# A change to a kernel

A Trainium2 kernel in Tile. Each change is traced through the code before it is run; then its result is given, and at the end why.

## The reference

~~~python
import math
import jax, jax.numpy as jnp
from jax import lax
import numpy as np
D_MODEL = 1024
BATCH = 1
SEQ = 1024
DEPTH = 1
GRID_W = 64
N_HEADS_A = 8
HEAD_DIM = 64
W_ATTN = N_HEADS_A * HEAD_DIM
WIN_H = 8
WIN_W = 16
N_BLOCKS_B = 8
BLOCK_W = 64
W_LRU = N_BLOCKS_B * BLOCK_W
CONV_W = 4
C_LRU = 8.0
SPLITS = (W_ATTN, W_ATTN, W_ATTN, W_ATTN, W_LRU, W_LRU, D_MODEL, D_MODEL)
D_IN = sum(SPLITS)
ALPHA = (2 * DEPTH) ** 0.25
BETA = (8 * DEPTH) ** -0.25
LN_EPS = 1e-5
kernel_name = "hybrid_natten_rglru_deepnorm_encoder"
def layer_norm(x, g, b):
    xf = x.astype(jnp.float32)
    mu = jnp.mean(xf, axis=-1, keepdims=True)
    var = jnp.mean(jnp.square(xf - mu), axis=-1, keepdims=True)
    y = (xf - mu) * lax.rsqrt(var + LN_EPS)
    return (y * g.astype(jnp.float32) + b.astype(jnp.float32)).astype(x.dtype)
def neighbourhood_attention(q, k, v, rpb):
    B, S, H, Dh = q.shape
    rows = S // GRID_W
    kh = min(WIN_H, rows)
    r = jnp.arange(rows)
    c = jnp.arange(GRID_W)
    rs = jnp.clip(r - kh // 2, 0, rows - kh)
    cs = jnp.clip(c - WIN_W // 2, 0, GRID_W - WIN_W)
    key_r = rs[:, None] + jnp.arange(kh)[None, :]
    key_c = cs[:, None] + jnp.arange(WIN_W)[None, :]
    dr = key_r - r[:, None] + (WIN_H - 1)
    dc = key_c - c[:, None] + (WIN_W - 1)
    n_keys = kh * WIN_W
    scale = Dh ** -0.5
    q_rows = (q * scale).reshape(B, rows, GRID_W, H, Dh).transpose(1, 0, 2, 3, 4)
    def row_fn(args):
        q_row, kr, drr = args
        idx = (kr[None, :, None] * GRID_W + key_c[:, None, :]).reshape(GRID_W, n_keys)
        k_g = k[:, idx]
        v_g = v[:, idx]
        bias = rpb[:, drr[:, None, None], dc[None, :, :]]
        bias = bias.transpose(0, 2, 1, 3).reshape(H, GRID_W, n_keys).astype(jnp.float32)
        s = jnp.einsum('bqhd,bqnhd->bhqn', q_row, k_g).astype(jnp.float32) + bias[None]
        p = jax.nn.softmax(s, axis=-1).astype(v.dtype)
        return jnp.einsum('bhqn,bqnhd->bqhd', p, v_g)
    o = lax.map(row_fn, (q_rows, key_r, dr))
    return o.transpose(1, 0, 2, 3, 4).reshape(B, S, H * Dh)
def centred_depthwise_conv(u, w, b):
    S = u.shape[1]
    left = CONV_W // 2
    up = jnp.pad(u, ((0, 0), (left, CONV_W - 1 - left), (0, 0)))
    out = sum(up[:, j:j + S] * w[j] for j in range(CONV_W))
    return out + b
def _lin_combine(e1, e2):
    a1, b1 = e1
    a2, b2 = e2
    return a1 * a2, a2 * b1 + b2
def rg_lru(x, w_gate, b_gate, lam, reverse):
    B, S, W = x.shape
    xb = x.reshape(B, S, N_BLOCKS_B, BLOCK_W)
    g = jnp.einsum('bsnd,gnde->gbsne', xb, w_gate) + b_gate[:, None, None]
    g = jax.nn.sigmoid(g.astype(jnp.float32)).reshape(2, B, S, W)
    r_gate, i_gate = g[0], g[1]
    log_a = -C_LRU * jax.nn.softplus(-lam.astype(jnp.float32)) * r_gate
    a = jnp.exp(log_a)
    mult = jnp.sqrt(-jnp.expm1(2.0 * log_a))
    first = S - 1 if reverse else 0
    pos = jnp.arange(S)[None, :, None]
    mult = jnp.where(pos == first, 1.0, mult)
    bx = mult * i_gate * x.astype(jnp.float32)
    _, h = lax.associative_scan(_lin_combine, (a, bx), axis=1, reverse=reverse)
    return h.astype(x.dtype)
def hybrid_layer(x, w_in, rpb, conv_w, conv_b, gate_w, gate_b, lam, w_ba, w_bb, b_merge, w_out, ln_g, ln_b):
    B, S, D = x.shape
    proj = x @ w_in
    offs = list(np.cumsum(SPLITS)[:-1])
    q, k, v, z_a, u, z_b, g_a, g_b = jnp.split(proj, offs, axis=-1)
    hs = (B, S, N_HEADS_A, HEAD_DIM)
    attn = neighbourhood_attention(q.reshape(hs), k.reshape(hs), v.reshape(hs), rpb)
    y_a = attn * jax.nn.silu(z_a)
    u = centred_depthwise_conv(u, conv_w, conv_b)
    h = rg_lru(u, gate_w[0], gate_b[0], lam[0], False) + rg_lru(u, gate_w[1], gate_b[1], lam[1], True)
    y_b = h * jax.nn.silu(z_b)
    m = jax.nn.sigmoid(g_a + b_merge[0]) * (y_a @ w_ba) + jax.nn.sigmoid(g_b + b_merge[1]) * (y_b @ w_bb)
    out = m @ w_out
    return layer_norm(ALPHA * x + out, ln_g, ln_b)
def setup_inputs(seed: int = 0) -> dict:
    key = jax.random.key(seed)
    ks = jax.random.split(key, 16)
    f32 = jnp.float32
    D = D_MODEL
    x = jax.random.normal(ks[0], (BATCH, SEQ, D), f32)
    emb_ln_g = 1.0 + 0.01 * jax.random.normal(ks[1], (D,), f32)
    emb_ln_b = 0.01 * jax.random.normal(ks[2], (D,), f32)
    w_in = jax.random.normal(ks[3], (DEPTH, D, D_IN), f32) * D ** -0.5
    rpb = 0.1 * jax.random.normal(ks[4], (DEPTH, N_HEADS_A, 2 * WIN_H - 1, 2 * WIN_W - 1), f32)
    conv_w = jax.random.normal(ks[5], (DEPTH, CONV_W, W_LRU), f32) * CONV_W ** -0.5
    conv_b = 0.01 * jax.random.normal(ks[6], (DEPTH, W_LRU), f32)
    lru_gate_w = jax.random.normal(ks[7], (DEPTH, 2, 2, N_BLOCKS_B, BLOCK_W, BLOCK_W), f32) * BLOCK_W ** -0.5
    lru_gate_b = 0.01 * jax.random.normal(ks[8], (DEPTH, 2, 2, N_BLOCKS_B, BLOCK_W), f32)
    a_c = jax.random.uniform(ks[9], (DEPTH, 2, W_LRU), f32, 0.9, 0.999)
    a_base = a_c ** (1.0 / C_LRU)
    lru_lambda = jnp.log(a_base) - jnp.log1p(-a_base)
    w_branch_attn = jax.random.normal(ks[10], (DEPTH, W_ATTN, D), f32) * (W_ATTN ** -0.5) * BETA
    w_branch_lru = jax.random.normal(ks[11], (DEPTH, W_LRU, D), f32) * (W_LRU ** -0.5) * BETA
    b_merge = 0.01 * jax.random.normal(ks[12], (DEPTH, 2, D), f32)
    w_out = jax.random.normal(ks[13], (DEPTH, D, D), f32) * (D ** -0.5) * BETA
    ln_g = 1.0 + 0.01 * jax.random.normal(ks[14], (DEPTH, D), f32)
    ln_b = 0.01 * jax.random.normal(ks[15], (DEPTH, D), f32)
    return {"x": x, "emb_ln_g": emb_ln_g, "emb_ln_b": emb_ln_b, "w_in": w_in, "rpb": rpb,
            "conv_w": conv_w, "conv_b": conv_b, "lru_gate_w": lru_gate_w, "lru_gate_b": lru_gate_b,
            "lru_lambda": lru_lambda, "w_branch_attn": w_branch_attn, "w_branch_lru": w_branch_lru,
            "b_merge": b_merge, "w_out": w_out, "ln_g": ln_g, "ln_b": ln_b}
def reference(x, emb_ln_g, emb_ln_b, w_in, rpb, conv_w, conv_b, lru_gate_w, lru_gate_b, lru_lambda,
              w_branch_attn, w_branch_lru, b_merge, w_out, ln_g, ln_b):
    h = layer_norm(x, emb_ln_g, emb_ln_b)
    for l in range(DEPTH):
        h = hybrid_layer(h, w_in[l], rpb[l], conv_w[l], conv_b[l], lru_gate_w[l], lru_gate_b[l],
                         lru_lambda[l], w_branch_attn[l], w_branch_lru[l], b_merge[l], w_out[l],
                         ln_g[l], ln_b[l])
    return h
_drawn_inputs = setup_inputs
def setup_inputs(seed=0):
    import zlib
    import numpy as np
    out = dict(_drawn_inputs(seed))
    spreads = {}
    factors = {'emb_ln_g': 5.257,
     'emb_ln_b': 4.091,
     'rpb': 8.0,
     'conv_b': 5.943,
     'lru_gate_b': 64.0,
     'w_branch_attn': 3.997,
     'b_merge': 35.963,
     'ln_g': 33.115,
     'ln_b': 32.956}
    for name, (base, spread) in spreads.items():
        noise = np.random.default_rng([zlib.crc32(name.encode()), seed]).standard_normal(out[name].shape)
        drawn = base * np.exp(spread * noise) if base else spread * noise
        out[name] = __import__('jax').numpy.asarray(drawn.astype(out[name].dtype))
    for name, factor in factors.items():
        out[name] = (out[name] * factor).astype(out[name].dtype)
    return out
~~~

## The kernel

This version passes the check below. Parts that the changes do not touch are left out, as marked.

~~~python
import itertools
import math
from contextlib import ExitStack
import concourse.bass as bass
import concourse.tile as tile
from concourse import mybir
from concourse._compat import with_exitstack
from concourse.masks import make_identity
F32 = mybir.dt.float32
F32R = mybir.dt.float32r
AF = mybir.ActivationFunctionType
ALU = mybir.AluOpType
P = 128
S = 1024
D = 1024
NK = D // P
H = 8
DH = 64
GR, GC = 16, 64
NT = S // P
HALF = 512
ALPHA = 2.0 ** 0.25
EPS = 1e-5
TWICE = 4.0
C_LRU = 8.0
N_PAIR = 17
WARM = 18, 4, 6
CONV_AT = (14, 31, 52, 73)
# ... lines 29 to 35 stand in the diff
BLOCKS = (1, 0, 6, 4, 3, 2, 5, 7)
SCORES = (0, 1, 2, 5, 6, 7, 3, 4)
PV_LAG = 3
FILL = (16, 20, 20, 20, 20, 20, 20, 20, 12)
BIAS_W = 7 * P
SM_CW, SM_CB, SM_GB, SM_LAM, SM_BM, SM_LN, SM_N = 0, 16, 20, 36, 44, 60, 76
HALVES = ((slice(0, 64), slice(64, P)), (slice(64, P), slice(0, 64)))
TILES = [(slice(0, GR), slice(8 * i, 8 * i + 8)) for i in range(NT)]
def near(t):
    return range(max(t - 1, 0), min(t + 2, NT))
def tiled(ap, n):
    return ap[:, n * HALF:(n + 1) * HALF].rearrange("p (j r c) -> p j r c", r=GR, c=8)
def gridded(ap, n):
    return ap.rearrange("p (r j c) -> p j r c", r=GR, c=8)[:, 4 * n:4 * n + 4]
@with_exitstack
def encoder_kernel(ctx, tc, x, xt, gb1, gb, w_qk, w_v, w_s, w_ba, w_bb, w_gate, smalls, bias, w_out, out):
    nc = tc.nc
    V, A, G, PE, SP = nc.vector, nc.scalar, nc.gpsimd, nc.tensor, nc.sync
# ... lines 54 to 58 left out
    dram = tc.alloc_tile_pool(name="dram", bufs=1, space=bass.MemoryType.DRAM)
# ... lines 60 to 65 left out
    places = itertools.chain((0, 1, 2, 3, 0, 1, 3, 0, 3, 2, 1, 3, 2, 0, 1), itertools.cycle((2, 3, 0, 1)))
# ... lines 67 to 72 left out
    h_d = dram.tile([NT, P, D], F32, name="h_d")
    v_d = dram.tile([4, P, NT, 4 * DH], F32, name="v_d")
    q_d = dram.tile([H // 2, P, 2, S], F32, name="q_d")
    k_d = dram.tile([H // 2, P, 2, S], F32, name="k_d")
    rs_d = dram.tile([H, NT, P], F32, name="rs_d")
# ... lines 78 to 89 left out
    kept = cst.tile([P, 8], F32, name="kept")
# ... lines 91 to 93 left out
    def pair(pl, shape, name, **kw):
        return [pl.tile(shape, F32R, name=f"{name}_{c}", **({**kw, "tag": kw["tag"] + c} if "tag" in kw else kw))
# ... lines 96 to 103 left out
    def mm3(o, ops, quantum=None, first=True, last=True):
        prods = [p for (lh, ll), (rh, rl) in ops for p in ((lh, rh), (ll, rh), (lh, rl))]
        for i, (a, b) in enumerate(prods):
# ... lines 107 to 110 left out
    def run(gen):
        for _ in gen:
            pass
    OPS = ("a11", "a12", "s2", "s1", "s3", "s4", "a22")
    INTO = dict(s2="a11", s3="a11", a22="a11", s4="s1")
    wpl = pool("wpl", "right")
    ln = pool("ln", "right")
    order = tc.manual_schedule(engines={V.engine, A.engine, G.engine, SP.engine})
    order.__enter__()
    v_tags = [f"w{o}{c}" for o in OPS for c in "hl"] + ["a11", "a22"]
    wv = [[wsp.tile([P, HALF], F32R, tag=t, bufs=2 if t == "a22" else 1, name=f"wv{c}{k}")
           for k, t in enumerate(v_tags[8 * c:8 * c + 8])] for c in range(2)]
# ... lines 123 to 126 left out
    zero = wsp.tile([P, P], mybir.dt.bfloat16, tag="a21", name="zero")
# ... lines 128 to 130 left out
    def qk_load(m):
        qk_s[m] = wpl.tile([P, NK, P], F32, tag="ws", bufs=1, name=f"wqk{m}_s")
        SP.dma_start(qk_s[m][:], w_qk[m])
# ... lines 134 to 136 left out
    def qk_lo(m):
        hi, lo = qk_w[m]
        lo_of(G, lo[:], qk_s.pop(m)[:], hi[:])
# ... lines 140 to 143 left out
    def load_x(i):
        xs[i] = ln.tile([P, D], F32, tag="x", bufs=5, name=f"x{i}")
        if i < 2:
            for sl in halves:
                SP.dma_start(xs[i][:, sl], x[i][:, sl])
        else:
            SP.dma_start(xs[i][:], x[i])
    def load_wv(c):
        for part in ((0,), (1,)) if c == 0 else ((0, 1),):
            k = 2 * (c % 2) + part[0]
            SP.dma_start(wvs[c // 2][:, k:k + len(part), :], w_v[c][:, part[0]:part[-1] + 1])
    def wv_hi(k):
        A.copy(wv[0][k][:], wvs[k // 4][:, k % 4, :])
    def wv_lo(k):
        lo_of(G, wv[1][k][:], wvs[k // 4][:, k % 4, :], wv[0][k][:])
    def warm_up(n):
        for _ in range(n):
            PE.matmul(clock[:, :P], zero[:], zero[:], start=True, stop=True)
    gps = [[psg.tile([P, HALF], F32, name=f"gps{z}{c}") for c in range(2)] for z in range(2)]
    halves = [slice(c * HALF, (c + 1) * HALF) for c in range(2)]
    def gb_spread(z, c):
        for k in range(4):
            r = 8 * z + 4 * c + k
            PE.transpose(gps[z][c][:, k * P:(k + 1) * P], gb_col[:, r:r + 1].to_broadcast([P, P]), ident[:])
    def gb_copy(z, c):
        A.copy(gb_t[z][c][:], gps[z][c][:])
    def ln_stats(i):
# ... lines 171 to 174 left out
        for c in range(2):
            V.bn_stats(st[:, 6 * c:6 * c + 6], xs[i][:, halves[c]])
        V.bn_aggr(mv[:], st[:].rearrange("p (c s) -> p c s", c=2))
        V.tensor_scalar(ve[:, 0:1], mv[:, 1:2], EPS, -0.5, ALU.add, ALU.mult)
    def ln_root(i):
        st, mv, sd, ve = sts[i]
        A.activation(sd, mv[:, 1:2], AF.Sqrt, bias=eps_t[:])
# ... lines 182 to 189 left out
    def ln_v(i, c):
        z, (st, mv, sd, ve), sl = xs[i], sts[i], halves[c]
# ... lines 192 to 195 left out
    def ln_scale(i):
# ... lines 197 to 199 left out
        A.activation(z[:], z[:], AF.Identity, bias=ve[:, 2:3], scale=sd)
    def ln_g(i):
        z = xs[i]
        for c in range(2):
            for w, op in enumerate((ALU.mult, ALU.add)):
                G.tensor_tensor(z[:, halves[c]], z[:, halves[c]], gb_t[w][c][:], op)
    def keep(i):
        SP.dma_start(h_d[i], xs[i][:])
    xts, bcs, bcp, both_xt = {}, {}, {}, [None]
    def load_xt(i):
# ... lines 210 to 213 left out
        SP.dma_start(xts[i], xt[i - 4])
# ... lines 215 to 217 left out
    def sts_rest(i):
        ln_rstd(i)
        st, mv, sd, ve = sts[i]
        V.tensor_scalar(kept[:, 2 * i - 8:2 * i - 7], mv[:, 0:1], -1.0, sd, ALU.mult, ALU.mult)
        V.tensor_copy(kept[:, 2 * i - 7:2 * i - 6], sd)
    def spread(i):
        bcp[i] = pst.tile([P, HALF], F32, tag="bank", name=f"bcp{i}")
        for z, col in enumerate((sts[i][1][:, 0:1], sts[i][2])):
            PE.transpose(bcp[i][:, z * P:(z + 1) * P], col.to_broadcast([P, P]), ident[:])
    def centred(i):
        bcs[i] = wsp.tile([P, 2, P], F32, tag=f"s{i - 3}", name=f"bc{i}")
        A.copy(bcs[i][:], bcp[i][:, :2 * P].rearrange("p (z t) -> p z t", z=2))
        for kk in range(2):
            t = xts[i][:, 4 * kk:4 * kk + 4, :]
            for z, op in enumerate((ALU.subtract, ALU.mult)):
                G.tensor_tensor(t, t, bcs[i][:, z:z + 1, :].to_broadcast([P, 4, P]), op)
    def affine(i):
        for k in range(NK):
            g, b = (sm[:, SM_LN + 8 * z + k:SM_LN + 8 * z + k + 1] for z in range(2))
            A.activation(xts[i][:, k, :], xts[i][:, k, :], AF.Identity, bias=b, scale=g)
# ... lines 238 to 244 left out
    def turn(i, kk):
        tp = tps[i, kk] = bank(f"tp{i}_{kk}")
# ... lines 247 to 249 left out
    def ti(i):
        return slice((i % 4) * P, (i % 4 + 1) * P)
# ... lines 252 to 260 left out
    def f(t, i):
        return t[:, :, ti(i)].bitcast(F32)
    def t_full(i):
        tag = ("a22", "a21", "a12", "a22")[i - 4]
        tt[i, 3] = wsp.tile([P, 4, P], F32, tag=tag, bufs=2 if tag == "a22" else 1, name=f"t3_{i}")[:]
# ... lines 266 to 268 left out
        u0, u1 = xts[i][:, 0:4, :], xts[i][:, 4:8, :]
        V.tensor_tensor(t1, u0, f(B11[0], i), ALU.subtract)
        V.tensor_tensor(t1, t1, f(B11[1], i), ALU.subtract)
        V.tensor_tensor(t2, u1, t1, ALU.subtract)
        V.tensor_tensor(t3, u1, u0, ALU.subtract)
# ... lines 274 to 280 left out
    def t_lo(i, *cs):
        for c in cs:
            lo_of(G, Ts[c][1][:, :, ti(i)], tt[i, c], Ts[c][0][:, :, ti(i)])
    vos, vn = {}, {}
    def v_part(i, kind, ks):
        if i not in vos:
            vos[i], vn[i] = bank(f"v{i}"), 0
        for k in ks:
            a = blocks[k // 4][i // 4][kind == "a"][:, k % 4, ti(i)]
            PE.matmul(vos[i][:], a, wv[kind == "w"][k][:], start=vn[i] == 0, stop=vn[i] == 23)
            vn[i] += 1
    outs = {}
    def v_hi(i):
        vs = outs["v", i] = ln.tile([P, H, 2, DH], F32R, tag="vs", bufs=2, name=f"vs{i}")
        A.copy(vs[:, :, 0, :], vos[i][:].rearrange("p (h d) -> p h d", d=DH))
    def v_lo(i):
        vs = outs["v", i]
        lo_of(V, vs[:, :, 1, :], vos.pop(i)[:].rearrange("p (h d) -> p h d", d=DH), vs[:, :, 0, :])
    def v_store(i):
        SP.dma_start(v_d[:, :, i, :].rearrange("h p c -> p h c"),
                     outs.pop(("v", i))[:].rearrange("p (h e) z d -> p h (e z d)", e=2).bitcast(F32))
    qos = {}
    def q_part(m, n, cols=slice(0, HALF)):
        if (m, n) not in qos:
            qos[m, n] = bank(f"q{m}_{n}")
        run(mm3(qos[m, n][:, cols], [([t[:, 4 * kk + k, :] for t in qk_w[m]], [t[:, k, cols] for t in blocks[kk][n]])
                                     for kk in range(2) for k in range(4)]))
    def q_hi(m, n):
        qs = outs["q", m, n] = ln.tile([P, 2, HALF], F32R, tag="vs", bufs=2, name=f"q{m}{n}")
        A.activation(qs[:, 0, :], qos[m, n][:], AF.Copy, scale=0.125)
# ... lines 311 to 313 left out
    def q_store(m, n):
        qs = outs.pop(("q", m, n))
        SP.dma_start(q_d[m][:, :, halves[n]], qs[:].bitcast(F32))
    s_a, s_w = {}, {}
    def s_load(p, *names):
        for z, o in enumerate(names if p < N_PAIR else ()):
            if p:
                t = wsp.tile([P, 4, P], F32, tag=o, bufs=2 if o == "a22" else 1, name=f"{o}_{p}f")[:]
            else:
                if z == 0 and o == "a11":
                    both = wpl.tile([P, 2, 4, P], F32, tag="ws", bufs=1, name="a11_0f")[:]
                elif z == 0:
                    both = both_xt[0][:, 1].rearrange("p (z k) f -> p z k f", z=2)
                t = both[:, z]
            SP.dma_start(t, w_s[p, ("a11", "a21", "a12", "a22").index(o)])
            s_a[p, o] = t
    def s_sum(p, *names):
        for o in names if p < N_PAIR else ():
            a, b, op = dict(s1=("a21", "a22", ALU.add), s2=("s1", "a11", ALU.subtract),
                            s3=("a11", "a21", ALU.subtract), s4=("a12", "s2", ALU.subtract))[o]
            t = s_a[p, o] = wsp.tile([P, 4, P], F32, tag=o, name=f"{o}_{p}f")[:]
            V.tensor_tensor(t, s_a[p, a], s_a[p, b], op)
    def s_hi(p, o):
        if p < N_PAIR:
            s_w[p, o] = pair(wsp, [P, 4, P], f"w{o}_{p}", tag="w" + o)
            (G.tensor_copy if p and o in HI_POOL else A.copy)(s_w[p, o][0][:], s_a[p, o])
    def s_lo(p, o):
        if p < N_PAIR:
            hi, lo = s_w[p, o]
            lo_of(G if p and o in LO_POOL else V, lo[:], s_a[p, o], hi[:])
    K0, K1, KS, BOTH = range(4), range(4, 8), range(8), range(2)
    A.dma_start(gb_row[:], gb1.rearrange("o z (r f) -> (o z r) f", f=P))
# ... lines 346 to 355 left out
    SP.dma_start(sm[:], smalls)
# ... lines 357 to 368 left out
    for ks in (slice(0, 2), slice(2, 4)):
# ... lines 370 to 372 left out
    v_part(0, "h", (0, 1))
    v_part(0, "w", (0,))
# ... lines 375 to 388 left out
    for k in KS[1:]:
        wv_lo(k)
    v_part(0, "h", (2,))
    v_part(0, "a", (0, 1, 2))
    v_part(0, "h", (3,))
    v_part(0, "w", (1,))
    v_part(0, "a", (3,))
    v_part(0, "h", (4,))
    v_part(0, "w", (2,))
    v_part(0, "h", (5,))
    v_part(0, "a", (4, 5))
    v_part(0, "w", (3,))
    v_part(0, "h", (6,))
    v_part(0, "a", (6,))
    v_part(0, "h", (7,))
# ... lines 404 to 412 left out
    v_part(0, "a", (7,))
    v_part(0, "w", (4, 5))
    v_part(1, "h", K0)
    turn(1, 1)
    turn_hi(1, 1)
    v_part(0, "w", (6,))
# ... lines 419 to 421 left out
    for z in BOTH:
        gb_copy(z, 0)
    v_part(1, "w", K0)
    ln_scale(2)
    for z in BOTH:
# ... lines 427 to 429 left out
    v_part(1, "h", K1)
    v_part(0, "w", (7,))
    v_hi(0)
    v_part(1, "a", KS)
    v_part(1, "w", K1)
    ln_sums(3)
    q_part(0, 0, slice(0, 256))
    ln_v(3, 0)
    ln_v(3, 1)
    v_hi(1)
# ... lines 440 to 449 left out
    def tile_lo(i):
        for kk in BOTH:
# ... lines 452 to 458 left out
    v_lo(0)
    v_store(0)
# ... lines 461 to 465 left out
    v_lo(1)
    v_store(1)
# ... lines 468 to 470 left out
    v_part(2, "h", KS)
# ... lines 472 to 475 left out
    for kind in "wa":
        v_part(2, kind, KS)
    stats_t(6)
    v_hi(2)
    v_part(3, "h", KS)
    spread(5)
    centred(5)
    v_lo(2)
    v_store(2)
    v_part(3, "w", KS)
# ... lines 486 to 489 left out
    v_part(3, "a", KS)
    lows_t(4)
    t_full(4)
    v_hi(3)
    v_lo(3)
    v_store(3)
    q_part(0, 0, slice(256, HALF))
    spread(7)
    centred(7)
    affine(5)
    q_hi(0, 0)
    t_places(1, 2, 3)
    t_hi(4, 2, 1, 3)
    t_lo(4, 2, 1, 3)
    q_lo(0, 0)
    q_store(0, 0)
    lows_t(5)
    t_full(5)
    q_part(1, 0)
    affine(6)
    q_hi(1, 0)
    q_lo(1, 0)
    q_store(1, 0)
    t_hi(5, 2, 1, 3)
# ... lines 514 to 552 stand in the diff
    q_part(0, 1)
    for o in OPS[3:5]:
        s_hi(0, o)
        s_lo(0, o)
    q_hi(0, 1)
    q_lo(0, 1)
    q_store(0, 1)
    s_load(1, "a22")
    q_part(1, 1)
    for o in OPS[5:]:
        s_hi(0, o)
        s_lo(0, o)
    t_places(4)
    T1, T2, T3, T4 = (Ts[c] for c in (1, 2, 3, 4))
    t_last(4)
    q_hi(1, 1)
    t_hi(4, 4)
    t_last(5)
# ... lines 571 to 582 left out
    ev = pool("ev", "right")
    lru = pool("lru", "right")
    sp = lru.tile([P, 8], F32, name="sp")
    nsp = lru.tile([P, 8], F32, name="nsp")
    t0, t1, t2 = (lru.tile([P, 8], F32, name=f"sp{c}") for c in range(3))
# ... lines 588 to 612 left out
    def take_u(m0):
        for m in (m0, m0 + 1):
            up = lru.tile([P, S + 3], F32, tag="up", bufs=2, name=f"up{m}")
# ... lines 616 to 626 left out
    def take_zg(dst, m0, name, col=None):
        def consume(mi, n, add, o, c=None):
# ... lines 629 to 631 left out
            z = ev.tile([P, HALF], F32, tag="z", bufs=5, name=f"{name}{m0}{mi}{n}")
            def squash():
                bias = {} if col is None else dict(bias=smh[:, col + m0 + mi:col + m0 + mi + 1])
                A.activation(z[:], c[:], AF.Tanh, scale=0.5, **bias)
            def store():
                if col is None:
                    V.scalar_tensor_tensor(z[:], z[:], 1.0, c[:], ALU.add, ALU.mult)
                SP.dma_start(dst[m0 + mi][:, n * HALF:(n + 1) * HALF], z[:])
            return [squash, store]
        return consume
    def take_q():
        def consume(mi, n, add, o, c=None):
# ... lines 644 to 646 left out
            t = lru.tile([P, 2, HALF], F32R, tag=("us0", "r", "i", "us1")[2 * mi + n], name=f"q2{mi}{n}")
            def high():
                A.activation(t[:, 0, :], c[:], AF.Copy, scale=0.125)
            def store():
                V.scalar_tensor_tensor(t[:, 1, :], c[:], 0.125, t[:, 0, :].bitcast(F32), ALU.mult, ALU.subtract)
                SP.dma_start(q_d[2 + mi][:, :, halves[n]], t[:].bitcast(F32))
            return [high, store]
        return consume
    def take_k(m0):
        def consume(mi, n, add, o, c=None):
# ... lines 657 to 659 left out
            tag, w = ("uc", S) if (mi, n) == (1, 1) else ("up", S + 3)
            t = lru.tile([P, w], F32R, tag=tag, bufs=2, name=f"k{m0}{mi}{n}")
# ... lines 662 to 664 left out
            def store():
                lo_of(V, lo, c[:], hi)
                SP.dma_start(k_d[m0 + mi][:, :, halves[n]], t[:, :S].rearrange("p (z f) -> p z f", z=2).bitcast(F32))
            return [high, store]
        return consume
    todo = {}
    def at(slot, pos, f):
        todo.setdefault((slot, pos), []).append(f)
    def conv_stage(t, slot):
        cw = SM_CW + 4 * t
        def begin():
            uc = lru.tile([P, S], F32, tag="uc", bufs=2, name=f"uc{t}")
            gs = ev.tile([P, 4, P], F32, tag="z", bufs=5, name=f"gw{t}")
            SP.dma_start(gs[:], w_gate[t])
            ucs[t] = [uc, [None, None], None, gs]
            A.activation(uc[:], ups[t][:, 0:S], AF.Identity, bias=sm[:, SM_CB + t:SM_CB + t + 1], scale=sm[:, cw:cw + 1])
        def tap(j):
            uc = ucs[t][0]
            V.scalar_tensor_tensor(uc[:], ups[t][:, j:j + S], sm[:, cw + j:cw + j + 1], uc[:], ALU.mult, ALU.add)
        def split(b):
            uc, us = ucs[t][:2]
            own, other = HALVES[b]
            us[b] = lru.tile([P, S], F32R, tag=f"us{b}", name=f"us{t}_{b}")
            A.copy(us[b][own], uc[own])
        def split_lo(b):
            uc, us = ucs[t][:2]
            own, other = HALVES[b]
            lo_of(V, us[b][other], uc[own], us[b][own])
        def weights():
            gw = ucs[t][2] = pair(lru, [P, 4, P], f"gw{t}", tag="gw")
            A.copy(gw[0][:], ucs[t][3][:])
        def weights_lo():
            hi, lo = ucs[t][2]
            lo_of(G, lo[:], ucs[t][3][:], hi[:])
        at(slot, 1, begin)
        for j in range(1, 4):
            at(slot + j, 1, lambda j=j: tap(j))
        at(slot + 2, 1, weights)
        at(slot + 3, 1, weights_lo)
        at(slot + 5, 1, lambda: split(0))
        at(slot + 6, 0, lambda: split_lo(0))
        at(slot + 6, 1, lambda: split(1))
        at(slot + 7, 0, lambda: split_lo(1))
    def gate_stage(t, d, slot):
        g = {}
        def gates(b):
            uc, us, gw, _ = ucs[t]
            if b == 0:
                for c in "ria":
                    g[c] = lru.tile([P, S], F32, tag=c, name=f"{c}{t}_{d}")
            o = psd.tile([P, 2, HALF], F32, tag="gates", name=f"g{t}{d}{b}")
            for n in range(2):
                for z, w in enumerate(gw):
                    PE.matmul(o[:, n, :], w[:, 2 * d + b, :], us[b][:, n * HALF:(n + 1) * HALF], start=z == 0, stop=z == 1)
            g["o"] = o[:].rearrange("p n f -> p (n f)")
        def sigmoid(b, c):
# ... lines 721 to 723 left out
            A.activation(g[c][own], g["o"][src], AF.Sigmoid, bias=sm[src, col:col + 1])
        def gated_input():
            G.tensor_tensor(g["i"][:], g["i"][:], ucs[t][0][:], ALU.mult)
        def decay():
            A.activation(g["a"][:], g["r"][:], AF.Exp, scale=nsp[:, d * 4 + t:d * 4 + t + 1])
        def growth():
            w = g["w"] = lru.tile([P, S], F32, tag="wh", bufs=2, name=f"w{t}_{d}")
            A.activation(w[:], g["r"][:], AF.Tanh, scale=sp[:, d * 4 + t:d * 4 + t + 1])
# ... lines 732 to 739 left out
        def inputs():
            first = S - 1 if d else 0
            V.memset(g["w"][:, first:first + 1], 1.0)
            G.tensor_tensor(g["w"][:], g["i"][:], g["w"][:], ALU.mult)
# ... lines 744 to 749 left out
        def fetch():
            for n in range(2):
                zs = g["out", n] = ev.tile([P, HALF], F32, tag="z", bufs=5, name=f"zs{t}_{n}")
                SP.dma_start(zs[:], zb_d[t][:, n * HALF:(n + 1) * HALF])
        def total():
            V.tensor_tensor(hsum[t][:], g["w"][:], hsum[t][:], ALU.add)
        def gated(n):
            zs = g["out", n]
            V.tensor_tensor(tiled(zs[:], 0), gridded(hsum[t][:], n), tiled(zs[:], 0), ALU.mult)
            SP.dma_start(yb_d[t][:, n * HALF:(n + 1) * HALF], zs[:])
        for b in range(2):
            at(slot + 2 * b, 1, lambda b=b: gates(b))
            for c in "ri":
                at(slot + 2 * b + 1, 1, lambda b=b, c=c: sigmoid(b, c))
        at(slot + 4, 0, gated_input)
        at(slot + 4, 1, decay)
        at(slot + 5, 1, growth)
        at(slot + 6, 1, square)
        at(slot + 7, 1, left)
        at(slot + 8, 1, root)
        at(slot + 9, 0, tables)
        at(slot + 9, 0, inputs)
        at(slot + 10, 1, scan)
        if d:
            at(slot + 10, 1, fetch)
            at(slot + 11, 1, total)
            for n in range(2):
                at(slot + 12 + n, 0, lambda n=n: gated(n))
    late, b_w, heads = {}, {}, {}
    def late_pools():
        lru.release()
# ... lines 781 to 784 left out
    def yb_load(t):
        SP.dma_start(late["yb"][1][:, t, :].bitcast(F32), yb_d[t])
# ... lines 787 to 792 left out
    def b_load(which, j):
        if j < NK:
            st = b_w[which, j] = ev.tile([P, 4, P], F32, tag="z", bufs=5, name=f"wb{which}{j}")
            SP.dma_start(st[:], (w_ba, w_bb)[which][j])
    def b_split(which, j, eng=None):
        if j < NK:
# ... lines 799 to 802 left out
            else:
                G.tensor_copy(hi[:], st[:])
            lo_of(G, lo[:], st[:], hi[:])
    def head_pool():
        for _ in range(2):
# ... lines 808 to 812 left out
    def load_q(h):
        hd = late["hd" if h % 2 else "hd0"]
        q = hd.tile([P, S], F32R, tag="qs", name=f"qs{h}")
        bt = hd.tile([P, BIAS_W], F32, tag="bias", name=f"bias{h}")
        SP.dma_start(q[:].bitcast(F32), q_d[h // 2][HALVES[h % 2][0]].rearrange("p z s -> (p z) s"))
        SP.dma_start(bt[:], bias[h])
        heads[h] = q, bt
    def load_k(h):
        k = late["hd"].tile([P, 2, S], F32R, tag="ks", bufs=2, name=f"ks{h}")
        SP.dma_start(k[:].rearrange("p z s -> p (z s)").bitcast(F32),
                     k_d[h // 2][HALVES[h % 2][0]].rearrange("p z s -> p (z s)").unsqueeze(1).to_broadcast([DH, 2, 2 * S]))
        heads[h] = heads[h][0], k, heads[h][1]
    def load_head(h):
        if h < H:
            load_q(h)
            load_k(h)
    def gates_a(j):
        return lambda: take_zg(ga_d, 2 * j, "ga", 0)
    def gates_b(j):
        return lambda: take_zg(gb_d, 2 * j, "gb", 8)
# ... lines 833 to 863 stand in the diff
    for t, slot in enumerate(CONV_AT):
        conv_stage(t, slot)
    for n, slot in enumerate(GATE_AT):
        gate_stage(n // 2, n % 2, slot)
    at(LATE_AT[0], 1, late_pools)
    at(LATE_AT[0] + 1, 1, lambda: b_load(1, 1))
    at(LATE_AT[0] + 2, 1, lambda: b_split(1, 0))
    at(LATE_AT[0] + 7, 1, lambda: b_split(1, 1))
    for t, slot in enumerate(LATE_AT[1:]):
        at(slot, 1, lambda t=t: yb_load(t))
        at(slot + 2, 1, lambda t=t: yb_hi(t))
        at(slot + 3, 0, lambda t=t: yb_lo(t))
    at(HEAD_AT, 1, head_pool)
    at(HEAD_AT, 1, lambda: load_k(0))
    at(HEAD_AT, 1, lambda: load_head(1))
    at(HEAD_AT - 3, 1, head_start)
    RHS = dict(a11=B11, s2=T2, s3=T3, s1=T1, a12=B21, a22=T4, s4=B22)
    ue, ub, takers = {}, {}, {}
    def evacuate(p, k):
# ... lines 883 to 885 left out
        def u(c):
            ue[c] = ev.tile([P, HALF], F32, tag=f"u{c}", name=f"u{c}_{p}")
            return ue[c][:]
        x = bk["a11"]
        if k == 0:
            A.copy(u(1), x[:])
        elif k == 1:
            return take(0, 0, ue[1], bk["a12"])
        elif k == 2:
            A.copy(u(2), x[:])
        elif k == 3:
            A.copy(u(3), bk["s1"][:])
        elif k == 4:
            return take(1, 1, ue[3], x, **({} if p in U_PAIRS else dict(c=bank(f"c22_{p}"))))
        elif k == 5:
            return take(0, 1, ue[2], bk["s1"])
# ... lines 902 to 904 left out
    def product(p, k):
        o = OPS[k]
        into = INTO.get(o, o)
        if into == o:
            ub[p][o] = bank(f"{o}_{p}")
        run(mm3(ub[p][into][:], [([t[:, c, :] for t in s_w[p, o]], [t[:, c, :] for t in RHS[o]]) for c in range(4)],
                first=into == o, last=o in ("a12", "s4", "a22")))
    mt = {}
    def g_load(which, j, n, **kw):
        if j < NK:
            g = mt[which, j, n] = ev.tile([P, HALF], F32, name=f"g{which}{j}{n}", **(kw or dict(tag="z", bufs=5)))
            SP.dma_start(g[:], (ga_d, gb_d)[which][j][:, n * HALF:(n + 1) * HALF])
    def b_group(which, j, n, y, o, ks=range(4)):
        yield from mm3(o[:], [([t[:, k, :] for t in b_w[which, j]], [t[k, n][:] if which == 0 else t[:, k, halves[n]] for t in y])
                              for k in ks],
                       quantum=1, first=ks[0] == 0, last=ks[-1] == 3)
    def b_gate(which, j, n, o):
        sl = slice(n * HALF, (n + 1) * HALF)
# ... lines 923 to 944 left out
    for slot in range(7 * N_PAIR + 4):
# ... lines 946 to 952 left out
        for f in todo.pop((slot, 0), ()):
# ... lines 954 to 958 left out
        if p < N_PAIR:
            product(p, k)
# ... lines 961 to 965 left out
        if k < 4:
            s_sum(p + 1, ("s1", "s2", "s3", "s4")[k])
        elif k == 4:
            s_load(p + 2, "a11", "a21", "a12", "a22")
        for f in todo.pop((slot, 1), ()):
# ... lines 971 to 973 left out
    assert not todo
# ... lines 975 to 979 left out
    ya = [{(k, n): yap.tile([P, HALF], F32R, tag=f"y{z}{k}{n}", name=f"ya{z}{k}{n}") for k in range(4) for n in BOTH}
          for z in BOTH]
    at0 = pool("at0")
    acc = [pst.tile([P, HALF], F32, tag=f"acc{g}", name=f"acc{g}") for g in range(2)]
    probs = [[at0.tile([P, P * len(near(t))], F32, name=f"p{z}_{t}") for t in range(NT)] for z in range(2)]
    vvs, sums, scs, tps, pts, attns, rsb, gates = {}, {}, {}, {}, {}, {}, {}, {}
    def load_v(hp):
        if hp < 4:
            vvs[hp] = at0.tile([P, NT, 2, 2 * DH], F32R, tag="vv", bufs=2, name=f"vv{hp}")
            SP.dma_start(vvs[hp][:].rearrange("p b e c -> p b (e c)").bitcast(F32), v_d[hp])
    def score(h, t):
        q, k, _ = heads[h]
        keys = slice(near(t).start * P, near(t).stop * P)
        o = scs[h, t] = pst.tile([P, HALF], F32, tag="s", bufs=2, name=f"s{h}_{t}")
        for z in range(2):
            PE.matmul(o[:, :P * len(near(t))], q[:, t * P:(t + 1) * P], k[:, z, keys], start=z == 0, stop=z == 1)
    def biased(h, t):
        w = P * len(near(t))
        b0 = 0 if t == 0 else 5 * P if t == NT - 1 else 2 * P
        if h not in sums:
            sums[h] = [at0.tile([P, NT], F32, tag=f"sum{c}", bufs=2, name=f"sum{c}{h}") for c in "ms"]
        o = scs.pop((h, t))
        s = scs[h, t] = at0.tile([P, 3 * P], F32, tag="sc", bufs=2, name=f"sc{h}_{t}")
        V.tensor_tensor_reduce(s[:, :w], o[:, :w], heads[h][2][:, b0:b0 + w], -1.0, 3.0e38, ALU.add, ALU.min,
                               accum_out=sums[h][0][:, t:t + 1])
    def exped(h, t):
        w = P * len(near(t))
        A.activation(probs[h % 2][t][:], scs.pop((h, t))[:, :w], AF.Exp, bias=sums[h][0][:, t:t + 1], scale=-1.0,
                     accum_out=sums[h][1][:, t:t + 1])
    def turned(h, b):
        tp = tps[h, b] = pst.tile([P, HALF], F32, tag="tp", bufs=2, name=f"pt{h}_{b}")
        for n, t in enumerate(near(b)):
            z = near(t).index(b)
            PE.transpose(tp[:, n * P:(n + 1) * P], probs[h % 2][t][:, z * P:(z + 1) * P], ident[:])
    def span(b):
        return slice(0, P * len(near(b)))
    def turned_hi(h, b):
        pt = pts[h, b] = pair(at0, [P, 3 * P], f"pt{h}_{b}", tag="pt", bufs=5)
        A.copy(pt[0][:, span(b)], tps[h, b][:, :P * len(near(b))])
    def turned_lo(h, b):
        pt = pts[h, b]
        lo_of(V, pt[1][:, span(b)], tps.pop((h, b))[:, :P * len(near(b))], pt[0][:, span(b)])
    def values(h, b):
        lo, hi = P * near(b).start, P * near(b).stop
        for z, pt in enumerate(pts[h, b]):
            for n in ((1,) if b > 4 else (0,) if b < 3 or b == 4 else BOTH):
                cut(h, b, n, z, pt, max(lo, n * HALF), min(hi, (n + 1) * HALF))
            if b == 3:
                cut(h, 4, 1, z, pts[h, 4][z], HALF, HALF + 256)
        for c in (() if b == 4 else (3, 4) if b == 3 else (b,)):
            del pts[h, c]
    def cut(h, b, n, z, pt, lo, hi):
        a = lo - P * near(b).start
# ... lines 1033 to 1039 stand in the diff
        if hp not in attns:
            attns[hp] = at0.tile([P, S], F32, tag="attn", name=f"attn{hp}")
        V.tensor_tensor(attns[hp][64 * e:64 * e + 64, g * HALF:(g + 1) * HALF], acc[g][0:64, :], rsb["t", g][0:64], ALU.add)
    def sums_inverted(h):
        V.reciprocal(sums[h][1][:], sums[h][1][:])
    def sums_turned(h, tp):
        sums[h].append(tp)
        PE.transpose(tp[0:NT, 3 * P:], sums[h][1][:], ident[:])
    def sums_out(h):
        r = at0.tile([NT, P], F32, tag="rs", bufs=2, name=f"rs{h}")
        A.copy(r[:], sums[h][2][0:NT, 3 * P:])
        SP.dma_start(rs_d[h], r[:])
    def sums_in(h):
        hp, e = divmod(h, 2)
        if e == 0:
            rsb[hp] = at0.tile([P, S], F32, tag="rsb", name=f"rsb{hp}")
        row = rs_d[h].rearrange("t q -> (t q)").rearrange("(o f) -> o f", o=1)
        SP.dma_start(rsb[hp][64 * e:64 * e + 64, :], row.broadcast_to([64, S]))
    def load_za(hp):
        gates[hp] = at0.tile([P, S], F32, tag="za", name=f"za{hp}")
        SP.dma_start(gates[hp][:], za_d[hp])
    def gate(hp, n):
        G.tensor_tensor(gates[hp][:, halves[n]], gates[hp][:, halves[n]], rsb[hp][:, halves[n]], ALU.mult)
    def gated(h, n):
        hp = h // 2
        at_, (hi, lo) = attns[hp][:, halves[n]], [t[hp, n][:] for t in ya]
        G.tensor_tensor(at_, at_, gates[hp][:, halves[n]], ALU.mult)
        G.tensor_copy(hi, at_)
        lo_of(G, lo, at_, hi)
    def last_half(g):
        h, hp = H - 1, H // 2 - 1
        def product(n):
            at_ = attns[hp][:, halves[n]]
            V.tensor_tensor(at_, at_, gates[hp][:, halves[n]], ALU.mult)
            A.copy(ya[0][hp, n][:], at_)
        def low(n):
            lo_of(V, ya[1][hp, n][:], attns[hp][:, halves[n]], ya[0][hp, n][:])
# ... lines 1077 to 1082 stand in the diff
            after = (1, j + 1) if j + 1 < NK else (0, 0)
            if j > 1:
                b_load(*after)
            for n in range(2):
                g_load(1, j + 1, n)
                o = pst.tile([P, HALF], F32, tag="mb", bufs=2, name=f"mb1{j}{n}")
                yield from b_group(1, j, n, yb, o)
                pending.append(lambda j=j, n=n, o=o: b_gate(1, j, n, o))
                if n == 0:
                    pending.append(lambda after=after: b_split(*after))
    fill, filled = filler(), 0
    todo.clear()
    load_v(0)
    for unit in range(-NT, H * NT + PV_LAG):
        h, c = divmod(unit, NT)
        before, b = divmod(unit - 1, NT)
        pv, pb = divmod(unit - PV_LAG, NT)
        if -1 <= before < H - 1:
            biased(before + 1, SCORES[b])
        if 0 <= before < H:
            turned_lo(before, BLOCKS[b])
        if 0 <= h < H:
            turned(h, BLOCKS[c])
            if c == 3:
                sums_turned(h, tps[h, BLOCKS[c]])
        if 0 <= pv < H:
            values(pv, BLOCKS[pb])
            if pb in (5, 7) and pv < H - 1:
                for d, f in enumerate((finish_a, finish_v) + ((gated,) if pv % 2 else ())):
                    todo.setdefault(unit + d + 1, []).append(lambda f=f, pv=pv, g=pb // 7: f(pv, g))
            elif pb in (5, 7):
                for d, f in enumerate(last_half(pb // 7)):
                    todo.setdefault(unit + d + 1, []).append(f)
# ... lines 1116 to 1126 left out
        for f in todo.pop(unit, ()):
# ... lines 1128 to 1142 left out
        want = sum(FILL[:h + 1]) + FILL[min(h + 1, H)] * (c + 1) // NT
        while filled < want and next(fill, True) is None:
            filled += 1
        if unit == H * NT:
# ... lines 1147 to 1150 left out
            def w_load(o, c):
                k, n = ("b11", "b12", "b21", "b22").index(o) // 2 * 4 + c, int(o[2]) - 1
                t = raw[o, c] = wop.tile([P, HALF], F32, tag=f"{o}{c}", name=f"w{o}_{c}")
                SP.dma_start(t[:], w_out[k * P:(k + 1) * P, halves[n]])
            b_load(0, 1)
            for n in range(2):
                g_load(0, 0, n, **(dict(tag="u3", bufs=1) if n else {}))
# ... lines 1158 to 1163 left out
    def job(slot, f, *args):
        jobs.setdefault(slot, []).append(lambda: f(*args))
# ... lines 1166 to 1169 left out
    def place(key, pl, tag, kind=F32R, **kw):
        return pl.tile([P, HALF], kind, tag=tag, name="".join(map(str, key)), **kw)
# ... lines 1172 to 1185 left out
    def split(slot):
        j, n = divmod(slot, 2)
        c, o, m = j % 4, got[slot], late["m", j, n]
        if n == 0:
            name = ("a11", "a12")[j // 4]
            high(name, c, o[:], ap, f"{name}h{c}")
            A.copy(m[:], o[:])
        elif j >= 4:
            high("a22", c, o[:], late["mp"], f"m{j}1")
    def split_lo(slot):
        j, n = divmod(slot, 2)
        c = j % 4
        if j < 4 and n:
            t = raw["s3", c] = place(("s3", c), ap, f"s3l{c}", F32)
            minus(t[:], late["m", c, 0][:], late["m", c, 1][:], G)
            return
        name = (("a11",), ("a12", "a22"))[j // 4][n]
        if name == "a12":
            low(name, c, late["m", j, 0][:], ap, f"{name}l{c}", G)
        else:
            low(name, c, got[slot][:], ap, f"{name}l{c}")
    def second(c, o):
        V.tensor_tensor(late["m", c, 1][:], late["m", c, 1][:], o[:], ALU.add)
        minus(o[:], o[:], raw["s3", c][:])
        high("s2", c, o[:], late["mp"], f"m{c}0")
    def fourth(c, o):
        low("s2", c, o[:], ap, f"s2l{c}")
        minus(o[:], late["m", c + 4, 0][:], o[:])
        high("s4", c, o[:], late["mp"], f"m{c + 4}0")
    def fourth_lo(c, o):
        low("s4", c, o[:], wop, f"s4l{c}")
    b_split(0, 1, A)
    for unit in range(H * NT + PV_LAG, H * NT + PV_LAG + 3):
        for f in todo.pop(unit, ()):
            f()
    assert not todo
    for slot in range(16):
        j, n = divmod(slot, 2)
        if slot > 1:
            jobs.setdefault(slot + 1, [])[:0] = [lambda s=slot: merge(s), lambda s=slot: split(s)]
# ... lines 1226 to 1230 left out
    def t1(c):
        t = raw["t1", c] = place(("t1", c), wop, f"t1{c}", F32)
        minus(t[:], raw["b12", c][:], raw["b11", c][:], G)
    def t2(c):
        t = raw["t2", c] = place(("t2", c), yap, f"y0{c}1", F32)
        minus(t[:], raw["b22", c][:], raw["t1", c][:], G)
    def t3(c):
        t = raw["t3", c] = raw["b12", c]
        minus(t[:], raw["b22", c][:], t[:], G)
# ... lines 1240 to 1245 left out
    def w_low(o, c, full, *home):
        homes[o, c] = spare.pop()
        spare.append(home)
        low(o, c, full[:], *homes[o, c], G)
    def z_load(p, r, n, pl, tag, **kw):
        z = zs[p, r, n] = pl.tile([P, HALF], F32, tag=tag, name=f"z{p}{r}{n}", **kw)
        SP.dma_start(z[:], h_d[p + 4 * r][:, halves[n]])
    def gb_load(c, n):
        t = gbs[c, n] = late["wb"].tile([P, HALF], F32, tag="wb" + "hl"[c], bufs=2, name=f"gb{c}{n}")
        SP.dma_start(t[:], gb[n][:, c, :])
    zs, gbs = {}, {}
    for c in range(4):
# ... lines 1258 to 1266 left out
        jobs[16].insert(c, lambda c=c: low("b21", c, raw["b21", c][:], yap, f"y1{c}1", G))
        job(16 + c, lambda c: z_load(c, 0, 0, ev, "z", bufs=5), c)
# ... lines 1269 to 1273 left out
        job(18 + c, lambda c: high("s1", c, late["m", c, 1][:], yap, f"y0{c}0"), c)
        job(19 + c, lambda c: w_high("t1", c, ev, *((f"u{c + 1}",) if c < 3 else ("z",)), **({} if c < 3 else dict(bufs=5))), c)
        job(20 + c, lambda c: w_low("s1", c, late["m", c, 1], late["mp"], f"m{c}1"), c)
# ... lines 1277 to 1283 left out
        job(25 + c, lambda c: high("s3", c, raw["s3", c][:], ap, f"s3h{c}"), c)
        job(27 + c, lambda c: low("s3", c, raw["s3", c][:], *((ap, f"s3l{c - 1}") if c else (wop, "spare3"))), c)
# ... lines 1286 to 1293 left out
    def seen(p, r, n, src):
        pieces = [slice(0, 256), slice(256, HALF)] if (p, r) == (3, 1) else [slice(0, HALF)]
# ... lines 1296 to 1298 left out
        for c, part in enumerate(pieces):
            c += n * len(pieces)
            V.bn_stats(st[:, 6 * c:6 * c + 6], src[:, part])
    def newton(mv, name, other, eng=V):
        sd, ve = small(f"sd{name}", 1, "sd", 2), small(f"ve{name}", 3, "ve", 2)
        A.activation(sd[:], mv[:, 1:2], AF.Sqrt, bias=eps_z[:])
        if eng is A:
            A.activation(ve[:, 0:1], mv[:, 1:2], AF.Identity, bias=eps_h[:], scale=-0.5)
            A.activation(ve[:, 2:3], mv[:, 0:1], AF.Copy, scale=-1.0)
# ... lines 1308 to 1315 left out
        for _ in other:
# ... lines 1317 to 1322 left out
    late_pieces = slice(0, 256), slice(256, HALF)
    def last_piece(c):
        part, o = late_pieces[c], late["y", c]
        V.tensor_tensor(banksW[3][:, part], zs[3, 1, 0][:, part], o[:, :256], ALU.add)
        for _ in range(3):
            yield
        V.bn_stats(stats[3, 1][:, 6 * c:6 * c + 6], banksW[3][:, part])
    def finished(p, r):
        mv = mean_var(p, r)
        sd, ve = newton(mv, f"{p}{r}", last_piece(0) if (p, r) == (2, 1) else iter(()), A)
        A.activation(ve[:, 1:2], ve[:, 2:3], AF.Copy, scale=sd[:])
        def normal(dst, n, part=slice(0, HALF)):
            A.activation(dst[:, part], zs[p, r, n][:, part], AF.Identity, bias=ve[:, 1:2], scale=sd[:])
        def scaled_on(n, *ops, part=slice(0, HALF)):
            z = zs[p, r, n][:, part]
            for c in ops:
                G.tensor_tensor(z, z, gbs[c, n][:, part], (ALU.mult, ALU.add)[c])
        def stored(n):
            SP.dma_start(out[p + 4 * r][:, halves[n]], zs[p, r, n][:])
        if (p, r) == (2, 1):
# ... lines 1343 to 1347 left out
            def right_half():
                normal(zs[p, r, 1], 1, slice(0, 384))
                normal(banksW[p], 1, slice(384, HALF))
                scaled_on(1, 0, 1, part=slice(0, 384))
            def right_rest():
                finish(p, r, slice(384, HALF))
# ... lines 1354 to 1364 left out
    def finish(p, r, part=slice(0, HALF)):
# ... lines 1366 to 1368 left out
    def finished_in_bank(p, r):
        finish(p, r)
        z = zs[p, r, 1]
        SP.dma_start(out[p + 4 * r][:, halves[1]], z[:])
    for (p, r), slot in IN_BANK.items():
# ... lines 1374 to 1400 left out
    FIRST = [("a11", "b11"), ("a12", "b21"), ("s2", "t2")]
    REST = [("s1", 0), ("s1", 1), ("s4", 0), ("s4", 1), ("s1", 2), ("s3", 0), ("s4", 2), ("a22", 0), ("s1", 3), ("s3", 1),
# ... lines 1403 to 1405 left out
    EVAC = dict(a11=first, a12=upper_left, s2=lambda p: begun(zs[p, 0, 1], banksX[p]),
                s1=lambda p: begun(zs[p, 1, 1], banksW[p]), s4=upper_right, s3=lower_right, a22=lower_left)
    for n, (a, b, p) in enumerate(plan[:-1]):
        jobs.setdefault(17 + n, []).insert(0, lambda a=a, p=p: EVAC[a](p))
    def o_product(a, b, p, o, cols=slice(0, HALF), **kw):
        rows = slice(p * P, (p + 1) * P)
# ... lines 1412 to 1416 left out
    for slot in range(16 + len(plan)):
# ... lines 1418 to 1489 left out
def kernel(**inputs):
# ... lines 1491 to 1513 left out
    bias = np.full((H, P, BIAS_W), -1e30, f)
# ... lines 1515 to 1535 left out
    for name, a in args.items():
        a = np.ascontiguousarray(a)
        arrays[f"in_{name}_dram"] = a
        aps.append(nc.dram_tensor(f"in_{name}_dram", a.shape, mybir.dt.from_np(a.dtype), kind="ExternalInput").ap())
# ... lines 1540 to 1546 left out
    for i, (rows, cols) in enumerate(TILES):
        res[rows, cols] = got[i].reshape(rows.stop - rows.start, cols.stop - cols.start, D)
    return res.reshape(1, S, D)
~~~

## The check

Each version is built for the chip and then run in the instruction-level simulator with its race detector on. The run must end, and the outputs must be finite and agree with the reference within bounds. A version can fail by a data race, a semaphore race, a deadlock, NaN or inf, wrong values, a read of memory that it has not written, or a refusal by the build. The simulator fills memory that was never written with NaN and refuses most reads of bytes that still belong to an earlier tile. Tile gives a tile its slot at its first write; tiles of one tag take their slots in the order in which the code first writes them, while other ready work may be reordered; a deadlock over slots is found when the kernel is built. The race detector takes semaphore waits and drains, with what follows from them, as order. Queue order serves between TensorE's matmuls and transposes, except in the row-tile case below; on another engine it does not order a compute instruction's write after an earlier compute instruction's read, whatever the distance. It also counts as data races, when nothing orders them, two engines on one PSUM bank and 32-partition quadrant, reads included; two matmuls from different row tiles of one tiling mode into one bank and quadrant; and two Pool instructions in which different Q7 cores both read or both write the same 16 partitions, the cores being counted from each operand's start partition. A wait on an engine's compute instruction covers its earlier compute instructions. Most reads of SBUF or PSUM bytes last written under another tensor's name are refused, padding included.

## Change 1, to the kernel above

~~~diff
--- before.py
+++ after.py
@@ -29,7 +29,7 @@
 GATE_AT = (21, 31, 42, 52, 63, 73, 84, 94)
 LATE_AT = (109, 109, 110, 111, 112)
 HEAD_AT = 116
-HERE_AT = 1
+HERE_AT = 2, 7
 LO_POOL = ("a11", "a22")
 HI_POOL = ("a12", "s2", "s1", "s3", "s4")
 U_PAIRS = (1, 6)
@@ -514,39 +514,39 @@
     t_lo(5, 2, 1, 3)
     lows_t(6)
     t_full(6)
+    s_load(0, "a11", "a12")
     for kind in "hwa":
         v_part(4, kind, KS)
     affine(7)
     v_hi(4)
     t_hi(6, 2, 1, 3)
     t_lo(6, 2, 1, 3)
+    s_load(0, "a21", "a22")
     v_lo(4)
     v_store(4)
+    for kind in "hwa":
+        v_part(5, kind, KS)
     lows_t(7)
     t_full(7)
-    for kind in "hwa":
-        v_part(5, kind, KS)
-    s_load(0, "a11", "a12")
+    v_hi(5)
+    v_lo(5)
+    s_load(1, "a21")
+    v_store(5)
     t_hi(7, 2, 1, 3)
     t_lo(7, 2, 1, 3)
-    v_hi(5)
-    v_lo(5)
-    v_store(5)
-    s_load(0, "a21", "a22")
-    s_load(1, "a21")
     for kind in "hwa":
         v_part(6, kind, KS)
+    s_sum(0, "s1", "s2", "s3", "s4")
     v_hi(6)
     v_lo(6)
+    s_load(1, "a12")
     v_store(6)
-    s_load(1, "a12")
-    s_sum(0, "s1", "s2", "s3", "s4")
     for kind in "hwa":
         v_part(7, kind, KS)
     v_hi(7)
     v_lo(7)
+    s_load(1, "a11")
     v_store(7)
-    s_load(1, "a11")
     for o in OPS[:3]:
         s_hi(0, o)
         s_lo(0, o)
@@ -833,31 +833,6 @@
     takes = [take_q, lambda: take_u(0), lambda: take_zg(zb_d, 0, "zb"), lambda: take_zg(za_d, 0, "za"), gates_a(0), gates_a(1),
              lambda: take_u(2), gates_b(0), lambda: take_zg(zb_d, 2, "zb"), gates_a(2), gates_b(1),
              lambda: take_k(0), gates_a(3), lambda: take_k(2), lambda: take_zg(za_d, 2, "za"), gates_b(2), gates_b(3)]
-    ln_row, hw = [], {}
-    def ln_rows():
-        for z in range(2):
-            t = lru.tile([P, D], F32, tag="wh", bufs=2, name=f"ln_row{z}")
-            SP.dma_start(t[:], gb1[:, z].broadcast_to([P, D]))
-            ln_row.append(t)
-    def tokens_in(i):
-        hw[i] = lru.tile([P, D], F32, name=f"hw{i}", **(dict(tag="uc", bufs=2) if i % 2 else dict(tag="a")))
-        SP.dma_start(hw[i][:], x[i])
-    def tokens_scaled(i):
-        n = 2 * i - 8
-        A.activation(hw[i][:], hw[i][:], AF.Identity, bias=kept[:, n:n + 1], scale=kept[:, n + 1:n + 2])
-    def tokens_gained(i, z, c):
-        t = hw[i][:, halves[c]]
-        G.tensor_tensor(t, t, ln_row[z][:, halves[c]], (ALU.mult, ALU.add)[z])
-    def tokens_out(i):
-        SP.dma_start(h_d[i], hw[i][:])
-    at(HERE_AT, 1, ln_rows)
-    for i in range(4, NT):
-        slot = HERE_AT + 4 * (i - 4)
-        at(slot, 1, lambda i=i: tokens_in(i))
-        at(slot + 2, 1, lambda i=i: tokens_scaled(i))
-        for n, (c, z) in enumerate(itertools.product(BOTH, BOTH)):
-            at(slot + 3 + n, 1, lambda i=i, z=z, c=c: tokens_gained(i, z, c))
-        at(slot + 7, 1, lambda i=i: tokens_out(i))
     rates = decay_rates()
     for slot in range(8, 14):
         at(slot, 1, lambda: next(rates))
@@ -1033,7 +1008,7 @@
         PE.matmul(acc[n][:, lo - n * HALF:hi - n * HALF], vvs[h // 2][:, b, h % 2, :], pt[:, a:a + hi - lo],
                   start=b in (1, 6) and z == 0, stop=z == 1 and b == (2, 7)[n])
     def finish_a(h, g):
-        rsb["t", g] = ev.tile([P, HALF], F32, tag=f"u{1 + g}", name=f"pvt{h}_{g}")
+        rsb["t", g] = ev.tile([P, HALF], F32, tag="u1", name=f"pvt{h}_{g}")
         A.copy(rsb["t", g][0:64], acc[g][64:128, :])
     def finish_v(h, g):
         hp, e = divmod(h, 2)
@@ -1077,6 +1052,25 @@
         if g == 0:
             return [lambda: finish_a(h, 0), lambda: finish_v(h, 0)]
         return [lambda: (finish_a(h, 1), product(0)), lambda: (finish_v(h, 1), low(0)), lambda: (product(1), low(1))]
+    rows, hw = {}, {}
+    def columns(m):
+        return slice(256 * (m // 2), 256 * (m // 2) + 256)
+    def tokens_in(m):
+        if m % 2 == 0:
+            rows[m // 2] = ev.tile([P, 2, 256], F32, tag="u0", name=f"ln_row{m // 2}")
+            SP.dma_start(rows[m // 2][:], gb1[:, :, columns(m)].broadcast_to([P, 2, 256]))
+        hw[m] = ev.tile([P, 2, 256], F32, tag=f"u{2 + m % 2}", name=f"hw{m}")
+        for z in range(2):
+            SP.dma_start(hw[m][:, z], x[4 + 2 * (m % 2) + z][:, columns(m)])
+    def tokens_scaled(m):
+        for z in range(2):
+            n = 4 * (m % 2) + 2 * z
+            A.activation(hw[m][:, z], hw[m][:, z], AF.Identity, bias=kept[:, n:n + 1], scale=kept[:, n + 1:n + 2])
+    def tokens_gained(m, z):
+        G.tensor_tensor(hw[m][:], hw[m][:], rows[m // 2][:, z:z + 1].to_broadcast([P, 2, 256]), (ALU.mult, ALU.add)[z])
+    def tokens_out(m):
+        for z in range(2):
+            SP.dma_start(h_d[4 + 2 * (m % 2) + z][:, columns(m)], hw[m][:, z])
     pending = []
     def filler():
         for j in range(1, NK):
~~~

### Trace

1. The diff, in order.
 - Constant: `HERE_AT = 1` becomes the tuple `2, 7`.
 - Prologue: `s_load(0, ...)`, `s_load(1, ...)` and `s_sum(0, ...)` move earlier. `v_part(5)`, `v_hi(5)`, `v_lo(5)` and `v_store(5)` move around `t_full(7)` and `t_hi(7)`. Tags touched: `ws`, `a11`, `a21`, `a12`, `s1` to `s4`, and the view `both_xt[0][:, 1]`.
 - Projection phase: the definitions `ln_rows`, `tokens_in`, `tokens_scaled`, `tokens_gained` and `tokens_out` go, with the `at(HERE_AT, ...)` line and the loop over `range(4, NT)`. Lru tags `wh`, `uc`, `a` lose these users, and `h_d[4..7]` loses these stores.
 - `finish_a`: tag `u{1+g}` becomes `u1` for both g.
 - Attention phase: new `rows`, `hw`, `columns`, `tokens_in(m)`, `tokens_scaled(m)`, `tokens_gained(m, z)`, `tokens_out(m)`, using ev tags `u0`, `u2`, `u3`.

2. `HERE_AT`. Printed uses before the change are `at(HERE_AT, 1, ln_rows)` and `slot = HERE_AT + 4 * (i - 4)`. Adding 4*(i-4) to a tuple would raise, but both lines are deleted. No line added by the diff reads `HERE_AT`. The tuple looks meant for two attention heads or places. This stays open as a question about who consumes it.

3. Prologue, a11 and a12 of product 0. `s_load(0, "a11", "a12")` writes the `ws` tile, bufs 1. Its former owners are the `wqk` staging tiles, read by `qk_lo`. Products `q_part(0, 0)` and `q_part(1, 0)` both come before in program order and read `qk_w`, which `qk_lo` fills, so the staging reads already stand earlier. No slot cycle appears.

4. Prologue, a21 and a22 of product 0. The target is `both_xt[0][:, 1]`, half of a tile that held transposed tokens. Is it the storage of `xts[7]`, which `t_full(7)` still reads as `u0, u1`? The load now comes before `t_full(7)` and after `t_lo(6, 2, 1, 3)`. The assignment of `both_xt` is in lines left out, so the printed lines do not settle which index owns that half. If it is index 7, the values of T for block 7 would be overwritten. If it is 5 or 6, all reads are earlier. The placement directly after `t_lo(6)` fits 6, but that is not proof; the risk is kept.

5. Wsp tags. `t_full` takes tags a22, a21, a12, a22 for i = 4, 5, 6, 7. `s_load(1, "a21")` follows `t_lo(5, 2, 1, 3)`, the last read of `t3_5`. `s_load(1, "a12")` follows `t_lo(6, ...)`, the last read of `t3_6`. `s_load(1, "a11")` needs the slot of the wv tile with tag a11; its last reader is `v_part(7)`, which still precedes the load. The load stands before `v_store(7)` on SP, and it waits only on TensorE, whose matmuls need no SP work behind it. `s_load(1, "a21")` before `v_store(5)` waits on the reads of `t3_5`, and these need no SP work behind it either. Closed.

6. `s_sum(0, ...)` now stands before `v_hi(6)`. It needs a11, a21, a12, a22 of product 0, all issued earlier, and slots `s1` to `s4`. Those held `bc4` to `bc7`, read last in `centred(i)`, and `centred(7)` is far earlier. V waits for loads. No cycle.

7. `v_part(5)` before `t_full(7)`. The A operand is `blocks[k // 4][1][...][:, k % 4, ti(5)]`, columns 128 to 256, which do not depend on block 7. `vs5` has tag `vs`, bufs 2; `vs4` is stored before by `v_store(4)`. Closed.

8. `finish_a`. Trips: for head h, g = 0 is scheduled at the unit after pb = 5, g = 1 after pb = 7. `pb` is a position in `BLOCKS = (1, 0, 6, 4, 3, 2, 5, 7)`, so 5 and 7 are two units apart. With pb = 5 at unit n, `finish_a(g=0)` at n+1, `finish_v(g=0)` at n+2, and `finish_a(g=1)` at n+3. The list for n+2 got `finish_v(0)`, appended at unit n; `finish_a(1)` was appended at n+2 to the list for n+3. The V read of `pvt_0` is thus traced before the A write of `pvt_1` in the same slot, and Tile orders the write after that read. V's `finish_v(0)` depends on `finish_a(0)`, already traced. No cycle. The last head: `last_half(0)` gives finish_a and finish_v at the next two units, `last_half(1)` the same shifted by one, in the same order. Closed.

9. New functions, legality. `rows[m // 2]` is [P, 2, 256] F32, 2 KiB per partition, the same as a [P, 512] tile. `G.tensor_tensor(hw[m][:], hw[m][:], rows[...][:, z:z + 1].to_broadcast([P, 2, 256]), ...)` is SBUF only, legal for Pool. Columns: m = 0..7 gives m // 2 = 0..3, each 256 wide, and tokens 4, 5 for even m and 6, 7 for odd m. Run for all eight m, `h_d[4..7]` would be fully covered. `kept` columns: n = 4*(m%2) + 2z gives 0, 2, 4, 6, which match `2 * i - 8`. The arithmetic is sound.

10. Who calls them? A search of added lines: the last hunk ends with `tokens_out`, then context `pending = []` and `def filler():`. No added line contains `tokens_in(`, `tokens_scaled(`, `tokens_gained(` or `tokens_out(` outside a `def`. Hunk offsets: -25 from the third, unchanged at the fourth, then the fifth replaces 6 lines by 25; no further hunk exists. The unit loop, including its left-out lines, is therefore identical to the passing version. There the names meant one-argument tokens i from 4, all driven by the `at` loop now deleted, so an old call there would repeat that work. The printed parts of the unit loop contain no call.

11. What remains that writes `h_d`? `keep(i)` does `SP.dma_start(h_d[i], xs[i][:])`, for tokens loaded in row form by `load_x`; the printed row work covers i = 0 to 3. Tokens 4 to 7 go through `load_xt` in transposed form, and `sts_rest` stores their statistics in `kept` (columns 0 to 7), for the row rebuild only. The old rebuild `SP.dma_start(h_d[i], hw[i][:])` for i = 4..7 is gone. After the change `kept` is written and never read by an executed line.

12. Who reads `h_d[4..7]`? `z_load(p, r, n, ...)` does `SP.dma_start(z[:], h_d[p + 4 * r][:, halves[n]])`. With r = 1, p = 0..3 it reads `h_d[4]` to `h_d[7]`, as the residual for the output. `zs[3, 1, 0]` is used in `last_piece` and `finished(p, r)` stores `out[p + 4 * r]`, so the r = 1 reads really occur. The DRAM tile `h_d` itself has writes (tokens 0 to 3), while bytes of tokens 4 to 7 are never written. The simulator fills those with NaN.

13. Removing the lru users frees tags `wh`, `uc`, `a` and removes waits only; `assert not todo` is unaffected by fewer entries. Nothing there fails earlier.

14. Weighing. The certain fault, on every schedule, is the read of unwritten `h_d[4..7]` by `z_load` after the new token functions are defined and never called. The possible fault is the early overwrite of `both_xt[0][:, 1]`, resting on unseen lines. The forecast is a read of memory that was never written. If the simulator lets the DMA copy pass, the same fault would show as NaN in the second half of the output.

Verdict before the run: it reads memory that it has not written, or goes out of bounds (chance of passing: 7 in 100).

### Result

The version produced NaN or inf.

~~~text
NonfiniteError: h_d_89 has 65536 nan elements, 100%
~~~

## Why change 1 failed

Another version passed the same check. Against the failing version:

~~~diff
--- before.py
+++ after.py
@@ -29,7 +29,7 @@
 GATE_AT = (21, 31, 42, 52, 63, 73, 84, 94)
 LATE_AT = (109, 109, 110, 111, 112)
 HEAD_AT = 116
-HERE_AT = 2, 7
+HERE_AT = 1, 8
 LO_POOL = ("a11", "a22")
 HI_POOL = ("a12", "s2", "s1", "s3", "s4")
 U_PAIRS = (1, 6)
@@ -1057,9 +1057,9 @@
         return slice(256 * (m // 2), 256 * (m // 2) + 256)
     def tokens_in(m):
         if m % 2 == 0:
-            rows[m // 2] = ev.tile([P, 2, 256], F32, tag="u0", name=f"ln_row{m // 2}")
+            rows[m // 2] = ev.tile([P, 2, 256], F32, tag="u3", name=f"ln_row{m // 2}")
             SP.dma_start(rows[m // 2][:], gb1[:, :, columns(m)].broadcast_to([P, 2, 256]))
-        hw[m] = ev.tile([P, 2, 256], F32, tag=f"u{2 + m % 2}", name=f"hw{m}")
+        hw[m] = ev.tile([P, 2, 256], F32, tag="u2", name=f"hw{m}")
         for z in range(2):
             SP.dma_start(hw[m][:, z], x[4 + 2 * (m % 2) + z][:, columns(m)])
     def tokens_scaled(m):
@@ -1086,6 +1086,10 @@
                     pending.append(lambda after=after: b_split(*after))
     fill, filled = filler(), 0
     todo.clear()
+    for m in range(8):
+        for d, f in ((0, tokens_in), (3, tokens_scaled), (4, lambda m: tokens_gained(m, 0)),
+                     (5, lambda m: tokens_gained(m, 1)), (6, tokens_out)):
+            todo.setdefault(HERE_AT[0] + HERE_AT[1] * m + d, []).append(lambda f=f, m=m: f(m))
     load_v(0)
     for unit in range(-NT, H * NT + PV_LAG):
         h, c = divmod(unit, NT)
~~~

`z_load` copies `h_d[p + 4 * r][:, halves[n]]`. With r = 1 that reads token blocks 4 to 7. Their former writer, the old `tokens_out` with `SP.dma_start(h_d[i], hw[i][:])`, was deleted together with the `at(...)` loop. The new `tokens_in`, `tokens_scaled`, `tokens_gained` and `tokens_out` are defined, but nothing printed calls them, so those blocks keep the simulator's NaN fill. One such half block is 128 × 512 = 65536 elements, exactly the count in the message, at 100%. The message names `h_d` but not the block or the reader; a `z_load` with r = 1 is the likely one.

The ground is the code, the stated check and the message: the bytes of the F32 tile `h_d` that nobody writes hold NaN, and the copy that reads them is reported as nonfinite.

The repair's loop over `range(8)` files all five stages in `todo`, after `todo.clear()`. Eight pieces of 256 columns for two token blocks each cover blocks 4 to 7, which cures the fault. The new `HERE_AT` values set start and stride, and the tag changes move slots; neither writes the missing bytes.

A chip would be harmed too: by the code, the residual of half the tokens would be taken from whatever bytes the DRAM held (not run).

The trace in hindsight. Steps 10 to 12 decided it: helpers defined but uncalled, old stores deleted, `z_load` still reading blocks 4 to 7. The cause is right. Step 14 ranked "a read of memory that was never written" first and NaN second; the message reports the NaN.

Step 2, "looks meant for two attention heads or places", is false: the pair is start and stride, `HERE_AT[0] + HERE_AT[1] * m`. Step 8, "`last_half(1)` the same shifted by one", is false: `last_half(0)` returns two entries, `last_half(1)` three. Step 10, "the names meant one-argument tokens i from 4", is false for one name: the old `tokens_gained(i, z, c)` took three arguments.

Step 4 rested on left-out lines for `both_xt`. The passing version keeps that early `s_load(0, "a21", "a22")`, so the doubt is settled for the simulator. The single `u1` tag of step 8 also stands in the passing version. Steps 10 and 11 could speak only for printed calls; the result supports them.

To carry over. When a change moves a producer from one phase to another by deleting its scheduled calls and defining new helpers, find the line that calls each new helper, and match every block that the consumer still reads from DRAM against a store that remains.
